# A change to a kernel

A Trainium2 kernel in Tile. Each change is traced through the code before it is run; then its result is given, and at the end why.

## The inputs

From the reference program:

~~~python
D_MODEL = 1024
BATCH = 1
SEQ = 512
DEPTH = 1
HG_HEADS = 4
HG_DK = 128
HG_DV = 128
HG_WIDTH = HG_HEADS * HG_DK
HG_CHUNK = 64
DA_HEADS = 4
DA_HEAD = 64
DA_VDIM = 2 * DA_HEAD
DA_QK_WIDTH = DA_HEADS * 2 * DA_HEAD
DA_WIDTH = DA_HEADS * DA_VDIM
Q_BLOCK = 128
ROPE_THETA = 10000.0
N_GROUPS = 4
EXPERTS_PER_GROUP = 8
N_EXPERTS = N_GROUPS * EXPERTS_PER_GROUP
TOP_K = 2
D_FF_EXPERT = 512
MOE_BLOCK = 128
EPS = 1e-6
IN_COLS = 4 * HG_WIDTH + 2 * DA_QK_WIDTH + DA_WIDTH + 2 * D_MODEL
N_MEM = 256
RMS_EPS = 1e-6
RW_HEADS = 8
RW_HEAD_DIM = 64
RW_WIDTH = RW_HEADS * RW_HEAD_DIM
RW_DECAY_LORA = 64
RW_AAA_LORA = 64
RW_GATE_LORA = 128
RW_GN_EPS = 64e-5
DSA_HEADS = 8
DSA_HEAD_DIM = 64
DSA_WIDTH = DSA_HEADS * DSA_HEAD_DIM
DSA_KV_RANK = 128
IDX_HEADS = 4
IDX_DIM = 64
IDX_TOPK_MAX = 256
X_HEADS = 4
X_HEAD_DIM = 256
X_WIDTH = X_HEADS * X_HEAD_DIM
N_EXPERTS_2 = N_GROUPS * EXPERTS_PER_GROUP
TOP_K_INNER = 2
D_EXPERT = 512
MOE_BLOCK_2 = 256
RW_COLS = sum(RW_SIZES)
def setup_inputs(seed=0):
    out = dict(first_inputs(seed))
    for name, value in second_inputs(seed + 1).items():
        if name != "x":
            out[name + "_2"] = value
    return out
def setup_inputs(seed=0):
    import zlib
    import numpy as np
    out = dict(_drawn_inputs(seed))
    spreads = {}
    factors = {'rw_w2_2': 5.525,
     'rw_a0_2': 3.102,
     'rw_k_k_2': 4.039,
     'rw_k_a_2': 3.235,
     'rw_ln_w_2': 3.67,
     'rw_ln_b_2': 5.35,
     'kv_norm_2': 5.374,
     'b_gate_2': 8.0,
     'norm_cross_2': 6.153,
     'norm_mem_2': 7.185,
     'b_router_g_2': 50.6,
     'b_router_e_2': 31.152,
     'norm_final_2': 7.755,
     'norm_ffn_2': 8.0}
    for name, (base, spread) in spreads.items():
        noise = np.random.default_rng([zlib.crc32(name.encode()), seed]).standard_normal(out[name].shape)
        drawn = base * np.exp(spread * noise) if base else spread * noise
        out[name] = jnp.asarray(drawn.astype(out[name].dtype))
    for name, factor in factors.items():
        out[name] = (out[name] * factor).astype(out[name].dtype)
    return out
~~~

## The kernel

This version passes the check below. Parts that the changes do not touch are left out, as marked.

~~~python
from contextlib import ExitStack
import itertools
import math
import numpy as np
import concourse.bass as bass
import concourse.tile as tile
from concourse import mybir
import concourse._compat as _compat
def _quiet(msg, *args, **kwargs):
    pass
_compat.warn_once_per_call_stack = _quiet
_compat.log.warn_once_per_call_stack = _quiet
try:
    bass.log.warn_once_per_call_stack = _quiet
except Exception:
    pass
F32 = mybir.dt.float32
F32R = mybir.dt.float32r
BF = mybir.dt.bfloat16
I32 = mybir.dt.int32
U32 = mybir.dt.uint32
AF = mybir.ActivationFunctionType
ALU = mybir.AluOpType
AX = mybir.AxisListType
PSUM = bass.MemoryType.PSUM
T = 512
# ... lines 27 to 34 stand in the diff
    return [_slots(w, k, n) for n in n_list for k in range(0, w.shape[0] // 128, 4)]
def _blocks256(w, n_list):
    n = w.shape[0] // 128
    a = [w[:, c:c + 256].reshape(n, 128, 256).transpose(1, 0, 2).reshape(128, n * 256)
         for m in n_list for c in (m, m + 256)]
    return a if n == 8 else [np.concatenate(a[i:i + 2], axis=1) for i in range(0, len(a), 2)]
def _cols(v):
    return v.reshape(-1, 128).T
def _router(g, wg, we, bg, be):
    w = np.concatenate([g[wg][0], g[we][0]], axis=1)
    w = np.ascontiguousarray(w.reshape(8, 128, 36).transpose(1, 0, 2).reshape(128, 288))
    return w, np.concatenate([g[bg][0], g[be][0]]).reshape(1, 36)
def _experts(w1, w3, w2):
    out = np.empty((32, 6, 128, 4, 512), np.float32)
    for j, w in enumerate((w1, w3)):
        out[:, 2 * j:2 * j + 2] = w.reshape(32, 2, 4, 128, 512).transpose(0, 1, 3, 2, 4)
    out[:, 4:6] = w2.reshape(32, 4, 128, 2, 512).transpose(0, 3, 2, 1, 4)
    return out.reshape(32, 6, 128, 2048)
def halves(w, a, b):
    return [w[j][:, h * 1024:(h + 1) * 1024] for j in range(a, b) for h in range(2)]
class Pack:
    def __init__(self):
        self.parts, self.at, self.n = [], {}, 0
    def add(self, name, a):
        self.at[name] = (self.n, a.shape[1])
        self.n += a.shape[1]
        self.parts.append(a)
    def array(self):
        return np.ascontiguousarray(np.concatenate(self.parts, axis=1), dtype=np.float32)
def prep(inp):
# ... lines 65 to 88 left out
    misc = np.concatenate([w[:, 1536:1792], w[:, 2432:2688]], axis=1)
    s = _blocks(misc, [0])
    ck = np.concatenate([w[:, 2688:2756], np.zeros((D, 60), np.float32), w[:, 2304:2432]], axis=1)
# ... lines 92 to 111 left out
    A["lora"] = np.concatenate([g["rw_w2_2"][0], g["rw_a2_2"][0]], axis=0)
    A["g2"] = np.ascontiguousarray(g["rw_g2_2"][0])
    wuk = g["w_uk_2"][0].transpose(1, 2, 0).reshape(4, 128, 128).transpose(1, 0, 2).reshape(128, 512)
    A["wukv"] = np.ascontiguousarray(np.concatenate([wuk, g["w_uv_2"][0].reshape(128, 512)], axis=1))
# ... lines 116 to 120 left out
    rope = np.concatenate([cs, cs, -sn, sn], axis=1)
# ... lines 122 to 129 left out
    cm.add("iota", np.tile(np.arange(256, dtype=np.float32)[None], (128, 1)))
    cm.add("tri", (i[:, None] < i[None, :]).astype(np.float32))
    cm.add("pidx", i[:, None].astype(np.float32))
    cm.add("m64", np.tile(64.0 * np.arange(1, 8, dtype=np.float32)[None], (128, 1)))
# ... lines 134 to 137 left out
    m = np.concatenate([i64[None, :] > i64[:, None], i64[None, :] >= i64[:, None]], axis=1).astype(np.float32)
# ... lines 139 to 142 left out
class Net:
    def __init__(self, tc, ins, out, at, dump=None):
        self.tc, self.nc, self.I, self.out, self.at = tc, tc.nc, ins, out, at
        self.dump = dump or {}
        self.es = ExitStack()
        self.pinned, self.late, self.moe_pool = False, None, None
        self.todo, self.ready, self.cur = [], [], []
        self.banks("a0", "a1", "a2", "a3")
    def d(self, name, ap):
        if name in self.dump:
            self.nc.gpsimd.dma_start(self.dump[name], ap)
    def split(self, hi, lo, src, scale=None, lo_eng=None):
        self.nc.scalar.activation(hi, src, AF.Copy)
        (lo_eng or self.nc.vector).tensor_sub(lo, src, hi.bitcast(F32))
    def mm3(self, out, l, r, start, stop):
        mm = self.mm
        mm(out, l[0], r[0], start=start, stop=False)
        mm(out, l[0], r[1], start=False, stop=False)
        mm(out, l[1], r[0], start=False, stop=stop)
    def mm(self, *a, **k):
        i = self.nc.tensor.matmul(*a, **k)
        if self.pinned:
            self.tc.keep_in_program_order(i)
    def persistent(self):
        tc, nc, es = self.tc, self.nc, self.es
        self.P = es.enter_context(tc.tile_pool(name="persist", bufs=1))
        self.ps = es.enter_context(tc.tile_pool(name="ps", bufs=1, space=PSUM))
        P = self.P
        self.acc = P.tile([128, 4, D], F32, name="acc")
        n = sum(v[1] for v in self.at["consts"].values())
        self.cst = P.tile([128, n], F32, name="cst")
        self.dram = es.enter_context(tc.tile_pool(name="dram", bufs=1, space=bass.MemoryType.DRAM))
        self.eps = P.tile([128, 1], F32, name="eps")
        nc.vector.memset(self.eps, 1e-6)
    def c(self, name):
        o, n = self.at["consts"][name]
        return self.cst[:, o:o + n]
    def reset(self, t):
        self.nc.gpsimd.memset(t, 1.0)
        self.nc.gpsimd.memset(t[:, 0:512:64], 0.0)
        return t
    def col(self, t, table, name):
        o, n = self.at[table][name]
        return t[:, o:o + n]
    def bank(self, tag, shape=(128, 512), bufs=1, dt=F32):
        if tag == "a":
            self.nbank = (self.nbank + 1) % len(self.bset)
            tag, bufs = self.bset[self.nbank], 1
        return self.ps.tile(list(shape), dt, name="ps_" + tag, tag=tag, bufs=bufs)
    def banks(self, *tags):
        self.bset, self.nbank = tags, -1
# ... lines 194 to 196 left out
        nc.scalar.activation(out if junk is None else junk, x, AF.Square, accum_out=ss[:, 0:1])
# ... lines 198 to 221 left out
    def _norm_tp(self, xs, gain, hi, lo):
        nc = self.nc
        w = len(xs) * 128
        for k0 in (0, 4):
            banks = [self.bank("a") for _ in range(4)]
            for t, x in enumerate(xs):
                for k, b in enumerate(banks, k0):
                    nc.tensor.transpose(b[:, t * 128:(t + 1) * 128], x[:, k * 128:(k + 1) * 128], self.c("ident"))
            for k, b in enumerate(banks, k0):
# ... lines 231 to 249 left out
    def wslot(self, src, pool, tag="wslot"):
        n = src.shape[1] // 512
        t = pool.tile([128, n, 512], F32, name="wslot", tag=tag)
        self.nc.sync.dma_start(t, src.rearrange("p (k n) -> p k n", k=n))
        return t
    def plan(self, items, first, turn):
        assert not self.todo
        self.todo, self.where = list(items), itertools.chain(first, itertools.cycle(turn))
    def ahead(self, n):
        while self.todo and len(self.ready) < n:
            pool, tag = next(self.where)
            pool = {"late": self.late, "moe": self.moe_pool}.get(pool, pool)
            self.ready.append(self.wslot(self.todo.pop(0), pool, tag))
    def next(self):
        self.ahead(1)
        return self.ready.pop(0)
    def row(self):
# ... lines 267 to 269 left out
        return self.cur.pop(0)
    def dense(self, *a, **k):
        for _ in self.dense_steps(*a, **k):
            pass
    def dense_steps(self, nk, act, mode, evac, wk, split_bufs=4, nt=4, pre="d", pool=()):
        nc = self.nc
        banks = [self.bank(pre + str(j)) for j in range(4 if mode == "T" else nt)]
        for k in range(nk):
# ... lines 278 to 283 left out
            ah, al = [a[k] if isinstance(a, list) else a[:, k, :] for a in act]
            for j, b in enumerate(banks):
                c = slice(j * 128, (j + 1) * 128)
# ... lines 287 to 291 left out
        for j, b in enumerate(banks):
            evac(j, b)
    def dense256(self, nk, act, evac, wk, split_bufs, tags):
        banks = [self.bank(t) for t in tags]
        for k in range(nk):
# ... lines 297 to 302 left out
            for j, b in enumerate(banks):
                c = slice((k % 2) * 256 + j * 128, (k % 2) * 256 + j * 128 + 128)
                self.mm3(b, (wh[:, c], wl[:, c]), (act[0][:, k, :], act[1][:, k, :]), k == 0, k == nk - 1)
        for j, b in enumerate(banks):
            evac(j, b)
    def dense1(self, rings, late):
        tc, nc, I = self.tc, self.nc, self.I
        es = ExitStack()
        A = es.enter_context(tc.tile_pool(name="d1a", bufs=1))
        ex = ExitStack()
        B = ex.enter_context(tc.tile_pool(name="d1b", bufs=1, side="right"))
        wk = es.enter_context(tc.tile_pool(name="d1w", bufs=1))
        self.plan(halves(I["wd1"], 0, 27), [], [(es.enter_context(tc.tile_pool(name="ring1", bufs=2)), "wslot")])
# ... lines 316 to 318 left out
        big = lambda tag, shape=(128, 4, 512), dt=F32: B.tile(list(shape), dt, name=tag, tag=tag)
# ... lines 320 to 367 left out
        for i in range(2):
            nc.gpsimd.tensor_mul(cc[:, :, i, :], rope[:, :, 0:64], g4[:, 0, i][:, None, :].broadcast_to([128, 4, 64]))
            nc.gpsimd.tensor_mul(sx[:, :, i, :], rope[:, :, 64:128], g4[:, 1, i][:, None, :].broadcast_to([128, 4, 64]))
# ... lines 371 to 374 left out
        nc.vector.reduce_sum(lm[:, 0:2], lt, axis=AX.X)
# ... lines 376 to 399 left out
        for t in range(4):
            sq = k4([128, 1024])
            nc.gpsimd.tensor_mul(sq, raw[:, t, :], raw[:, t, :])
            nc.vector.reduce_sum(ss[:, t], sq.rearrange("p (i h d) -> p i h d", i=2, h=8), axis=AX.X)
# ... lines 404 to 406 left out
        for t in range(4):
            nv = raw[:, t, :].rearrange("p (i h d) -> p i h d", i=2, h=8)
            nc.vector.tensor_mul(nv, nv, rr[:, t][:, :, :, None].broadcast_to([128, 2, 8, 64]))
            a = k4([128, 2, 8, 64])
            bt = k4([128, 2, 8, 64])
            for i in range(2):
                nc.vector.tensor_mul(a[:, i], nv[:, i], cc[:, t, i][:, None, :].broadcast_to([128, 8, 64]))
                for s in range(2):
                    d0 = slice(s * 32, s * 32 + 32)
                    d1 = slice(32 - s * 32, 64 - s * 32)
                    nc.gpsimd.tensor_mul(bt[:, i, :, d0], nv[:, i, :, d1],
                                         sx[:, t, i, d0][:, None, :].broadcast_to([128, 8, 32]))
# ... lines 419 to 425 left out
        for h in range(4):
            vh = dv[:, :, h * 128:(h + 1) * 128]
            aT = B.tile([128, 4, 512], F32, name="aT", bufs=2)
            for i in range(4):
                n = (i + 1) * 128
                qs = slice(i * 128, n)
                st = wk.tile([128, 8], F32, name="da_st", bufs=4)
                ps = []
                for m in range(2):
                    r = slice(m * 64, (m + 1) * 64)
# ... lines 436 to 438 left out
                    nc.vector.reduce_max(st[:, m:m + 1], b[:, :n], axis=AX.X)
# ... lines 440 to 443 left out
                    ps.append(pe)
# ... lines 445 to 448 left out
                b = self.bank("a2")
# ... lines 450 to 452 left out
            b = self.bank("a2")
# ... lines 454 to 456 left out
        self.banks("a0", "a1", "a2")
# ... lines 458 to 479 left out
        self.banks("a3")
# ... lines 481 to 496 left out
        for h in range(4):
# ... lines 498 to 501 left out
            nc.vector.tensor_tensor(v4(dr), bh, bh[:, :, 31:32].broadcast_to([128, 8, 64]), op=ALU.subtract)
            nc.vector.tensor_tensor(v4(de), bh, bh[:, :, 63:64].broadcast_to([128, 8, 64]), op=ALU.subtract)
# ... lines 504 to 515 left out
        S = B.tile([128, 4, 128], F32, name="hgS", bufs=2)
        nc.vector.memset(S, 0.0)
        for m in range(4):
            tok = slice(m * 128, (m + 1) * 128)
            b = self.bank("a", (128, 4, 64))
            for h in range(4):
                for p in range(2):
                    c = slice(m * 128 + p * 64, m * 128 + p * 64 + 64)
                    nc.tensor.matmul(b[p * 64:(p + 1) * 64, h, :], krel[:, h, c], qrel[:, h, c], start=True, stop=True)
            sc = k2([128, 4, 64])
            nc.vector.tensor_mul(sc, b, self.c("inc64")[:, None, :].broadcast_to([128, 4, 64]))
# ... lines 527 to 531 left out
            for p in range(2):
                r = slice(p * 64, (p + 1) * 64)
                c = slice(m * 128 + p * 64, m * 128 + p * 64 + 64)
                So = S
                if 2 * m + p < 7:
# ... lines 537 to 539 left out
                    S = B.tile([128, 4, 128], F32, name="hgS", bufs=2)
# ... lines 541 to 596 left out
        ex.close()
# ... lines 598 to 607 left out
    def route_load(self, pool, wr_d, br_d, gain_d):
# ... lines 609 to 621 left out
        nc.vector.tensor_tensor(self.wr, self.wr, self.gain[:, :, None].broadcast_to([128, 8, 36]), op=ALU.mult)
    def warm(self, tag, n, x):
        b = self.bank(tag, (128, 64))
        for _ in range(n):
            self.nc.tensor.matmul(b, self.oneb, x[:, 0:64], start=True, stop=True)
    def route_half(self, i, tmp):
        nc = self.nc
        if i == 0:
            self.lps = self.bank("a3", (128, 4, 36))
            self.banks("a0", "a1", "a2")
        if i:
            xl = self.late.tile([128, 4, 512], F32, name="xl", tag="xg")
# ... lines 634 to 658 left out
    def moe(self, W, ring, memory=False):
        tc, nc = self.tc, self.nc
        es = ExitStack()
        L = es.enter_context(tc.tile_pool(name="moe", bufs=1))
        self.moe_pool = es.enter_context(tc.tile_pool(name="ringm", bufs=NM))
        acc, cm, br, rs, lps, gain = self.acc, self.cm, self.br, self.rs, self.lps, self.gain
        cget = lambda nm: self.col(cm, "constsm", nm)
        ident, iota, pidx = self.c("ident"), cget("iota"), cget("pidx")
# ... lines 667 to 671 left out
        xgs = lambda: self.late.tile([128, 8, 256], F32, name="xg", tag="xg")
# ... lines 673 to 699 left out
        nc.vector.tensor_tensor(ge, iota[:, None, 0:4].broadcast_to([128, 4, 4]),
                                mf[:, :, 0:1].broadcast_to([128, 4, 4]), op=ALU.is_equal)
        nc.vector.tensor_scalar(ge, ge, -1.0, 1.0e30, op0=ALU.add, op1=ALU.mult)
        em = L.tile([128, 4, 32], F32, name="em")
        nc.vector.tensor_tensor(em.rearrange("p t (g e) -> p t g e", g=4),
                                lg[:, :, 4:36].rearrange("p t (g e) -> p t g e", g=4),
                                ge[:, :, :, None].broadcast_to([128, 4, 4, 8]), op=ALU.add)
# ... lines 707 to 711 left out
        nc.vector.tensor_tensor(M, iota[:, None, None, 0:32].broadcast_to([128, 4, 2, 32]),
                                mf[:, :, 0:2][:, :, :, None].broadcast_to([128, 4, 2, 32]), op=ALU.is_equal)
        C = L.tile([128, 4, 32], BF, name="C")
        nc.vector.tensor_add(C, M[:, :, 0, :], M[:, :, 1, :])
        rps = self.bank("d2", (128, 5, 32))
# ... lines 717 to 724 left out
        nc.vector.tensor_tensor(mt, M, rps[:, 0:4, None, :].broadcast_to([128, 4, 2, 32]), op=ALU.mult)
        rk = L.tile([128, 3, 4, 2], F32, name="rk")
        nc.vector.reduce_sum(rk[:, 0], mt, axis=AX.X)
        m64 = cget("m64")
        q7 = L.tile([128, 8, 7], F32, name="q7")
        nc.vector.tensor_tensor(q7, rk[:, 0].rearrange("p t j -> p (t j)")[:, :, None].broadcast_to([128, 8, 7]),
                                m64[:, None, :].broadcast_to([128, 8, 7]), op=ALU.is_ge)
        nc.vector.reduce_sum(rk[:, 1].rearrange("p t j -> p (t j)"), q7, axis=AX.X)
        key = L.tile([128, 4, 2], F32, name="key")
        nc.vector.scalar_tensor_tensor(key, mf[:, :, 0:2], 64.0, rk[:, 0], op0=ALU.mult, op1=ALU.add)
        nc.vector.scalar_tensor_tensor(key, rk[:, 1], 1984.0, key, op0=ALU.mult, op1=ALU.add)
        cnt = L.tile([128, 32], F32, name="cnt")
        nc.vector.tensor_copy(cnt, rps[:, 4, :])
        G = L.tile([128, 4, 2], F32, name="G")
        gm = L.tile([128, 4, 32, 2], F32R, name="gm")
        def weights():
            g2 = L.tile([128, 4, 4], F32, name="ge2")
            nc.vector.tensor_tensor(g2, lg[:, :, 0:4], mv[:, 0, :, 0:1].broadcast_to([128, 4, 4]), op=ALU.subtract)
            nc.scalar.activation(g2, g2, AF.Exp)
            gw = L.tile([128, 8, 4], F32, name="gw")
            nc.vector.reduce_sum(gw[:, 0, :], g2, axis=AX.X)
            nc.vector.reciprocal(gw[:, 1, :], gw[:, 0, :])
            nc.vector.tensor_sub(gw[:, 2, :], mv[:, 1, :, 1], mv[:, 1, :, 0])
            nc.scalar.activation(gw[:, 3, :], gw[:, 2, :], AF.Exp)
            nc.vector.tensor_scalar(gw[:, 4, :], gw[:, 3, :], 1.0, None, op0=ALU.add)
            nc.vector.reciprocal(gw[:, 5, :], gw[:, 4, :])
            nc.vector.tensor_mul(G[:, :, 0], gw[:, 1, :], gw[:, 5, :])
            nc.vector.tensor_mul(G[:, :, 1], G[:, :, 0], gw[:, 3, :])
            nc.vector.tensor_tensor(mt, M, G[:, :, :, None].broadcast_to([128, 4, 2, 32]), op=ALU.mult)
            nc.vector.tensor_add(M[:, :, 0, :], mt[:, :, 0, :], mt[:, :, 1, :])
# ... lines 755 to 761 stand in the diff
                                         start=(t == 0 and i == 0), stop=(t == 3 and i == 1))
                if k % 2:
                    nc.scalar.activation(xg[:, k, :n], b[:, :n], AF.Copy, scale=gain[:, k:k + 1])
                else:
                    nc.vector.tensor_scalar(xg[:, k, :n], b[:, :n], gain[:, k:k + 1], None, op0=ALU.mult)
        def scat(sid):
            S = L.tile([128, 512], F32R, name="S")
# ... lines 769 to 775 stand in the diff
                b = self.bank("d%d" % j)
                for k in range(8):
                    if first and j == 0:
                        first(k)
                    for e, w in enumerate(halves):
                        r = slice(e * m, e * m + m)
                        nc.tensor.matmul(b[r, :], xg[:, k, c0 + e * m:c0 + e * m + m], w(2 * j + k // 4)[:, k % 4, :],
# ... lines 783 to 788 stand in the diff
            b = self.bank("d2", (128, 4, 128))
            for f in range(4):
# ... lines 791 to 800 stand in the diff
                        nc.tensor.matmul(b[r, :], hT[:, f, r], w(4 + n)[:, f, :], start=(f == 0), stop=(f == 3))
                c = slice(n * 512, (n + 1) * 512)
# ... lines 803 to 812 stand in the diff
        def extra():
            sid = L.tile([128, 1], F32, name="x_sid")
            nc.vector.memset(sid, -1.0)
            n = nc.values_load(exi[0:1, 16:17], min_val=0, max_val=15)
            with tc.For_i(0, n):
                e = nc.values_load(exi[0:1, 0:1], min_val=0, max_val=31)
                io = L.tile([128, 128], F32, name="x_io", tag="s1")
                nc.vector.memset(io, -1.0)
                nc.vector.tensor_scalar(io[:, 0:64], iota[:, 0:64], xt[:, 1, 0:1], None, op0=ALU.add)
# ... lines 822 to 828 stand in the diff
                                                   op0=ALU.is_equal, op1=ALU.add)
                    for j in range(2):
                        nc.vector.tensor_scalar(og[:, j, :], io, key[:, t, j:j + 1], G[:, t, j:j + 1],
                                                op0=ALU.is_equal, op1=ALU.mult)
                    nc.vector.tensor_add(og[:, 0, :], og[:, 0, :], og[:, 1, :])
                    nc.tensor.matmul(bg, og[:, 0, :], onec, start=(t == 0), stop=(t == 3))
                gc = L.tile([128, 1], F32, name="gc", bufs=4)
                nc.vector.tensor_copy(gc, bg[:, 0:1])
                xg = xgs()
                gather(oh, 128, xg)
                ws = {}
                def w(i):
                    if i not in ws:
                        ws[i] = self.wslot(W[e, i], ring)
                    return ws[i]
                ffn(xg, 0, [w], lambda: (gc, scat(sid)))
                nc.vector.tensor_copy(xt[:, 2, 0:15], xt[:, 1, 1:16])
                nc.vector.tensor_copy(xt[:, 1, 0:15], xt[:, 2, 0:15])
                nc.vector.tensor_copy(xt[:, 3, 0:15], xt[:, 0, 1:16])
                nc.vector.tensor_copy(xt[:, 0, 0:15], xt[:, 3, 0:15])
                nc.vector.tensor_copy(exi[:, 0:15], xt[:, 3, 0:15])
        def keys_values():
            m32 = xgs()
            nc.scalar.dma_start(m32, self.memd)
            mm = [yys().rearrange("p i (k n) -> p i k n", k=4) for _ in range(2)]
            mh, ml = [m[:, 0] for m in mm], [m[:, 1] for m in mm]
            for g in range(2):
                for q in range(2):
                    c = slice(2 * q, 2 * q + 2)
                    self.split(mh[g][:, c, :], ml[g][:, c, :], m32[:, 4 * g + 2 * q:4 * g + 2 * q + 2, :])
            self.kvd = self.dram.tile([2, 2, 128, 4, 256], F32, name="kvd")
            wo = L.tile([128, 4, 256], F32R, name="oh")
            for v in range(2):
                for i in range(2):
                    banks = [self.bank("a") for _ in range(2)]
                    for k in range(8):
                        raw = self.row()
                        if k % 2:
                            wh, wl = wo[:, 0:2, :].rearrange("p t n -> p (t n)"), wo[:, 2:4, :].rearrange("p t n -> p (t n)")
                        else:
                            wh = L.tile([128, 512], F32R, name="S")
                            wl = L.tile([128, 512], F32R, name="s1")
                        with tc.high_priority():
                            self.split(wh, wl, raw)
                        ah, al = mh[k // 4][:, k % 4, :], ml[k // 4][:, k % 4, :]
                        for j in range(2 if v else 4):
                            c = slice(j * 128, (j + 1) * 128)
                            if v:
                                out, l, r = banks[j], (ah[:, c], al[:, c]), (wh, wl)
                            else:
                                out, l, r = banks[j // 2][:, (j % 2) * 256:(j % 2) * 256 + 256], (wh[:, c], wl[:, c]), (ah, al)
                            first = k == 0 and (v == 1 or j % 2 == 0)
                            nc.tensor.matmul(out, l[0], r[0], start=first, stop=False, skip_group_check=True)
                            nc.tensor.matmul(out, l[0], r[1], start=False, stop=False, skip_group_check=True)
                            nc.tensor.matmul(out, l[1], r[0], start=False, stop=k == 7, skip_group_check=True)
                    o = m32[:, 4 * i:4 * i + 4, :]
                    for j in range(2):
                        nc.scalar.activation(o[:, 2 * j:2 * j + 2, :].rearrange("p k n -> p (k n)"), banks[j], AF.Copy)
# ... lines 887 to 952 stand in the diff
            ws = {}
            def half(e):
                def w(i):
                    while (i, e) not in ws:
                        n = len(ws)
# ... lines 958 to 964 stand in the diff
        return [W[2 * p + e, i] for p in range(16) for i in range(6) for e in range(2)]
    def dense2(self):
        tc, nc, I = self.tc, self.nc, self.I
        es = ExitStack()
        A = es.enter_context(tc.tile_pool(name="d2a", bufs=1))
        wk = es.enter_context(tc.tile_pool(name="d2w", bufs=1))
        self.plan(halves(I["wd2"], 0, 27), [], [(es.enter_context(tc.tile_pool(name="ring2", bufs=2)), "wslot")])
        k2 = lambda shape, dt=F32: wk.tile(shape, dt, name="k2", bufs=4)
        k3 = lambda shape, dt=F32: wk.tile(shape, dt, name="k3", bufs=3)
        big = lambda tag, shape=(128, 4, 512), dt=F32: A.tile(list(shape), dt, name=tag, tag=tag)
        dense = lambda nk, act, mode, evac, pre="d", pool=(): self.dense(nk, act, mode, evac, wk, split_bufs=3, pre=pre, pool=pool)
        ident = self.c("ident")
        n = sum(v[1] for v in self.at["cols2"].values())
        cols = A.tile([128, n], F32, name="cols2")
        nc.scalar.dma_start(cols, I["cols2"])
# ... lines 980 to 1017 left out
        xg = A.tile([128, 512], F32, name="xg")
        def ev_misc(j, b):
            if j < 2:
                shifted((xw, xg)[j], b, 12 + j)
# ... lines 1022 to 1040 left out
        nc.scalar.activation(xg, xg, AF.Tanh, scale=0.5)
# ... lines 1042 to 1045 left out
        for p in range(4):
            pc = slice(p * 128, (p + 1) * 128)
# ... lines 1048 to 1075 left out
        def gram(Gx, ms, s, x):
            w = (x.stop - x.start) * 64
            y = slice(x.start * 64, x.stop * 64)
            n = len(ms)
            bs = [self.bank("a", (128, n, 4, w)) for _ in range(2)]
            for i, m in enumerate(ms):
                for q in range(4):
                    for hp in range(2):
                        r = slice(hp * 64, hp * 64 + 64)
                        for u in range(2):
                            c = 2 * m + u
                            nc.tensor.matmul(bs[hp][u * 64:u * 64 + 64, i, q, :], BK[r, q, c, s, :],
                                             AR[r, q, c, x, :].rearrange("p s n -> p (s n)"), start=True, stop=True)
            for hp in range(2):
                gv = Gx[:, ms[0]:ms[0] + n].rearrange("p m (q e) n -> p m q e n", e=2)[:, :, :, hp, y]
                nc.vector.tensor_tensor(gv, bs[hp], mgram[:, None, None, y].broadcast_to([128, n, 4, w]), op=ALU.mult)
        for m in (0, 2):
            gram(GB, (m, m + 1), 0, slice(0, 1))
# ... lines 1094 to 1104 left out
        for u in range(31):
# ... lines 1106 to 1108 left out
            nc.vector.tensor_tensor(tv, Lsy[:, u, u + 1:32, None].broadcast_to(sh),
                                    Xs[:, 0, u, None, 0:u + 1].broadcast_to(sh), op=ALU.mult)
# ... lines 1111 to 1117 left out
        nc.vector.tensor_scalar(xg, xg, 0.5, 0.5, op0=ALU.mult, op1=ALU.add)
        for p in range(4):
            pc = slice(p * 128, (p + 1) * 128)
# ... lines 1121 to 1132 left out
        for m in range(4):
            gram(GK, (m,), 1, slice(0, 2))
        for m in (0, 2):
            gram(GB, (m, m + 1), 0, slice(1, 2))
        BKt = [big("r"), big("k")]
        for p in range(4):
            for s in range(2):
                sp = k2([128, 512])
                nc.vector.tensor_tensor(v4(sp), BK[:, p, :, s, :], Pc[:, p, :, None].broadcast_to([128, 8, 64]), op=ALU.mult)
# ... lines 1142 to 1155 left out
        b = self.bank("d2")
# ... lines 1157 to 1159 left out
        b = self.bank("d3", (128, 4, 4))
# ... lines 1161 to 1186 left out
        for i in range(1, 4):
            n = (i + 1) * 128
            sc = scs[i]
            for h in range(4):
                r = slice((h % 2) * 64, (h % 2) * 64 + 64)
# ... lines 1192 to 1200 left out
        def select():
            for i in range(1, 4):
# ... lines 1203 to 1206 left out
                for _ in range(16):
# ... lines 1208 to 1210 left out
                nc.vector.tensor_scalar(bias[:, bo[i]:bo[i] + n], sc[:, :n], -2.0e38, NEG, op0=ALU.is_gt, op1=ALU.mult)
# ... lines 1212 to 1224 left out
        for m in range(4):
            for u in range(2):
                lo, up = slice(u * 64, u * 64 + 32), slice(u * 64 + 32, u * 64 + 64)
# ... lines 1228 to 1245 left out
        def some(it, n):
            for _ in range(n):
                next(it, None)
        S = big("S", (128, 2, 4, 128))
        nc.gpsimd.memset(S, 0.0)
        self.pinned = True
        for c in range(8):
            m, u = divmod(c, 2)
            r = slice(u * 64, u * 64 + 64)
            So, Sn = S[:, c % 2], S[:, 1 - c % 2]
            b = self.bank("a", (128, 8, 64))
            for h in range(8):
                self.mm(b[r, h, :], GK[r, m, h, 0:64], Vt[r, m, h * 64:(h + 1) * 64], start=(h == 0), stop=False,
                                 skip_group_check=True)
            if c:
                for q in range(4):
                    self.mm(b[r, 2 * q:2 * q + 2, :].rearrange("p h n -> p (h n)"), AR[:, q, c, 0, :], So[:, q, :],
# ... lines 1263 to 1267 left out
            for h in range(8):
                self.mm(b[r, h, :], Z[r, m, h, :], R[r, h, :], start=True, stop=True)
# ... lines 1270 to 1272 left out
            bs = self.bank("a", (128, 4, 64))
            if c < 7:
                if c:
                    for e in range(2):
                        x = slice(e * 64, e * 64 + 64)
                        nc.gpsimd.tensor_tensor(Sn[x, :, x], So[x, :, x], Pc[x, :, c:c + 1].broadcast_to([64, 4, 64]),
                                                op=ALU.mult)
                for h in range(8):
                    o = bs[(h % 2) * 64:(h % 2) * 64 + 64, h // 2, :]
                    self.mm(o, BKt[1][r, m, h * 64:(h + 1) * 64], Vt[r, m, h * 64:(h + 1) * 64],
                                     start=(h < 2), stop=False, skip_group_check=True)
                for h in range(8):
                    o = bs[(h % 2) * 64:(h % 2) * 64 + 64, h // 2, :]
                    self.mm(o, BKt[0][r, m, h * 64:(h + 1) * 64], U[r, h, :], start=False, stop=False,
                                     skip_group_check=True)
                for e in range(2):
                    x = slice(e * 64, e * 64 + 64)
                    if c:
                        nc.vector.tensor_add(Sn[x, :, x], Sn[x, :, x], bs[x])
                    else:
                        nc.vector.tensor_copy(Sn[x, :, x], bs[x])
            yp = self.bank("a", (128, 4, 64))
            for h in range(8):
                o = yp[(h % 2) * 64:(h % 2) * 64 + 64, h // 2, :]
                self.mm(o, Vt[r, m, h * 64:(h + 1) * 64], GK[r, m, h, 64:128], start=(h < 2), stop=False,
                                 skip_group_check=True)
                self.mm(o, U[r, h, :], GB[r, m, h, 64:128], start=False, stop=False, skip_group_check=True)
            if c:
                for q in range(4):
                    self.mm(yp[:, q, :], So[:, q, :], AR[:, q, c, 1, :], start=False, stop=False,
                                     skip_group_check=True)
            nc.scalar.activation(AR[:, :, c, 1, :], yp, AF.Copy)
            some(others, 1)
            some(select, 4)
        self.pinned = False
        for _ in select:
            pass
        g2w = big("Vt", (128, 512))
        nc.scalar.dma_start(g2w, I["g2"])
# ... lines 1312 to 1326 left out
        for p in range(4):
# ... lines 1328 to 1333 left out
            nc.tensor.matmul(b, g2w[:, p * 128:(p + 1) * 128], xg, start=True, stop=True)
# ... lines 1335 to 1337 left out
        for _ in others:
            pass
        def latent(h):
            r = slice((h % 2) * 64, (h % 2) * 64 + 64)
            b = self.bank(("d2", "a3")[h % 2])
# ... lines 1343 to 1349 left out
        for h in range(8):
            ql = qn
            pT = pTs[:, h % 2]
            bo_ = self.bank("d3")
            for i in range(4):
                n = (i + 1) * 128
                qs = slice(i * 128, n)
                b = self.bank(("d0", "d1", "a2")[turn % 3])
# ... lines 1358 to 1360 left out
                nc.vector.reduce_max(st[:, 0:1], b[:, :n], axis=AX.X)
# ... lines 1362 to 1366 left out
                b = self.bank(("d2", "a3")[turn % 2])
# ... lines 1368 to 1375 left out
            r = slice((h % 2) * 64, (h % 2) * 64 + 64)
            ol = k3([128, 512])
            nc.scalar.activation(ol, bo_, AF.Copy)
            b = self.bank("d2")
# ... lines 1380 to 1383 left out
        for i in range(2, 4):
            for x in range(2):
                self.dense256(8, hT, lambda j, b: ev_g(i, 2 * x + j, b), wk, 3, ("a0", "a1"))
        for i in range(2):
            for x in range(2):
# ... lines 1389 to 1391 left out
                self.dense256(4, ya, ev_a, wk, 3, ("a0", "a1"))
# ... lines 1393 to 1413 left out
    def cross(self, rings, late):
        tc, nc, I = self.tc, self.nc, self.I
# ... lines 1416 to 1418 left out
        ex = ExitStack()
        B = ex.enter_context(tc.tile_pool(name="xb", bufs=1, side="right"))
# ... lines 1421 to 1440 left out
        for i in range(2):
            self.dense(8, hT, "T", lambda j, b: nc.scalar.activation(qx[:, 4 * i + j, :], b, AF.Copy), A, split_bufs=3)
            oT.append(A.tile([128, 2, 4, 512], F32R, name="oT%d" % i, tag="hT0" if i else "oT"))
            for h in range(2 * i, 2 * i + 2):
                pT = B.tile([128, 2, 512], F32, name="xpT", bufs=2)
                for g in range(2):
                    b = self.bank("a0", (128, 2, 256))
# ... lines 1448 to 1452 left out
                    nc.vector.reduce_max(st[:, 0, :], b, axis=AX.X)
# ... lines 1454 to 1459 left out
                    nc.vector.tensor_tensor(pe, pe, st[:, 3, :, None].broadcast_to([128, 2, 256]), op=ALU.mult)
                    b = self.bank("a1", (128, 2, 256))
# ... lines 1462 to 1472 left out
        ex.close()
# ... lines 1474 to 1483 left out
        tc, nc, I = self.tc, self.nc, self.I
# ... lines 1485 to 1499 left out
def net(tc, I, out, at, dump=None):
    N = Net(tc, I, out, at, dump)
    N.persistent()
    def rings(es, n, table, name, first, mid=[]):
        pre = es.enter_context(tc.tile_pool(name="route", bufs=1, side="right"))
# ... lines 1505 to 1509 left out
        k = len(first)
        z, yy, xg, m = ("late", "wslot"), ("late", "yy"), ("late", "xg"), ("moe", "wslot")
        seq = [x] * 2 + [y] * NRING
        if k == 3:
            seq += [yy] * 2 + [z] * 2 + [x] * 2 + [y] + [xg] + [m] * NM
            turn = [y] * (NRING - 1) + [z] * 2 + [x] * 2 + [y] + [m] * NM
        else:
            seq += [z] * 2 + [x] * 2 + [y] + [yy] * 2 + [y] * 5 + [xg] + [m] * NM
            turn = [y] + [z] * 2 + [x] * 2 + [y] * (NRING - 1) + [m] * NM
        N.plan(first + w[:12 * KVP] + mid + w[12 * KVP:], seq, turn)
        r.append(x[0])
    def late(es):
        N.late = es.enter_context(tc.tile_pool(name="late", bufs=2, side="right"))
    es, r = ExitStack(), []
    N.dense1(lambda first: rings(es, 1, "cols1", "norm_moe", first, [I["wd2"][j] for j in range(27, 35)]),
             lambda: late(es))
    N.d("x1", N.acc)
    N.moe(I["wm1"], r.pop(), True)
    es.close()
    N.banks("a0", "a1", "a2", "a3")
# ... lines 1530 to 1533 left out
    N.cross(lambda first: rings(es, 2, "cols2", "norm_ffn_2", first), lambda: late(es))
    N.d("h2", N.acc)
    N.moe(I["wm2"], r.pop())
# ... lines 1537 to 1542 left out
def kernel(**inputs):
# ... lines 1544 to 1546 left out
    at = A.pop("_at")
    nc = _bacc.Bacc("TRN2", target_bir_lowering=False, num_devices=1)
    I = {}
# ... lines 1550 to 1553 left out
        I[name] = nc.dram_tensor("in_%s_dram" % name, a.shape, mybir.dt.from_np(a.dtype), kind="ExternalInput").ap()
# ... lines 1555 to 1559 left out
~~~

## The check

Each version is built for the chip and then run in the instruction-level simulator with its race detector on. The run must end, and the outputs must be finite and agree with the reference within bounds. A version can fail by a data race, a semaphore race, a deadlock, NaN or inf, wrong values, a read of memory that it has not written, or a refusal by the build. The simulator fills memory that was never written with NaN and refuses most reads of bytes that still belong to an earlier tile. Tile gives a tile its slot at its first write; tiles of one tag take their slots in the order in which the code first writes them, while other ready work may be reordered; a deadlock over slots is found when the kernel is built.

## Change 1, to the kernel above

~~~diff
--- before.py
+++ after.py
@@ -27,8 +27,8 @@
 D = 1024
 NEG = -1.0e30
 NRING = 7
-KVP = 9
-NM = 1
+KVP = 8
+NM = 2
 def _slots(w, k0, n0):
     return w[k0 * 128:(k0 + 4) * 128, n0:n0 + 512].reshape(4, 128, 512).transpose(1, 0, 2).reshape(128, 2048)
 def _blocks(w, n_list):
@@ -755,7 +755,7 @@
             self.split(gm[:, :, :, 0], gm[:, :, :, 1], M[:, :, 0, :])
         def gather(oh, n, xg, ks=range(8)):
             for k in ks:
-                b = self.bank("a", bufs=4)
+                b = self.bank(("d3", "a3")[k % 2])
                 for t in range(4):
                     for i in range(2):
                         nc.tensor.matmul(b[:, :n], xs[i][:, t, k * 128:(k + 1) * 128], oh[:, t, :n],
@@ -769,7 +769,7 @@
             nc.vector.tensor_scalar(S, krow[:, 0, :], sid, None, op0=ALU.is_equal)
             nc.vector.scalar_tensor_tensor(S, krow[:, 1, :], sid, S.bitcast(F32), op0=ALU.is_equal, op1=ALU.add)
             return S
-        def ffn(xg, c0, halves, rest, first=None):
+        def ffn(xg, c0, halves, rest, first=None, fill=lambda n: None):
             m = 128 // len(halves)
             hb = []
             for j in range(2):
@@ -783,6 +783,7 @@
                                          start=(k == 0), stop=(k == 7))
                 hb.append(b)
             gcol, S = rest()
+            fill(2)
             s1 = L.tile([128, 512], F32, name="s1")
             nc.scalar.activation(s1, hb[0], AF.Silu)
             nc.vector.tensor_mul(s1, hb[1], s1)
@@ -791,10 +792,11 @@
                 nc.tensor.transpose(b[:, f, :], s1[:, f * 128:(f + 1) * 128], ident)
             hT = L.tile([128, 4, 128], F32, name="hidT")
             nc.scalar.activation(hT, b, AF.Copy)
+            fill(1)
             yy = yys()
             y = [yy[:, i, :] for i in range(2)]
             for n in range(2):
-                b = self.bank("a", bufs=4)
+                b = self.bank("a")
                 for f in range(4):
                     for e, w in enumerate(halves):
                         r = slice(e * m, e * m + m)
@@ -803,10 +805,11 @@
                 nc.scalar.activation(y[0][:, c], b, AF.Copy, scale=gcol)
                 nc.vector.scalar_tensor_tensor(y[1][:, c], b, gcol, y[0][:, c].bitcast(F32),
                                                op0=ALU.mult, op1=ALU.subtract)
+            fill(1)
             for n in range(2):
                 c = slice(n * 512, (n + 1) * 512)
                 for t in range(4):
-                    b = self.bank("a", bufs=4)
+                    b = self.bank("a")
                     for i in range(2):
                         nc.tensor.matmul(b, S[:, t * 128:(t + 1) * 128], y[i][:, c], start=(i == 0), stop=(i == 1))
                     nc.vector.tensor_add(acc[:, t, c], acc[:, t, c], b)
@@ -822,7 +825,7 @@
                 nc.vector.tensor_add(sid[0:64], pidx[0:64], xt[0:64, 1, 0:1])
                 oh = L.tile([128, 4, 256], F32R, name="oh")
                 og = L.tile([128, 2, 128], F32, name="x_og", tag="hidT")
-                bg = self.bank("d3", (128, 2))
+                bg = self.bank("d2", (128, 2))
                 for t in range(4):
                     nc.vector.tensor_scalar(oh[:, t, 0:128], io, key[:, t, 0:1], None, op0=ALU.is_equal)
                     nc.vector.scalar_tensor_tensor(oh[:, t, 0:128], io, key[:, t, 1:2], oh[:, t, 0:128].bitcast(F32),
@@ -887,66 +890,66 @@
                     nc.scalar.dma_start(self.kvd[v, i], o)
         krow = L.tile([128, 2, 512], F32, name="krow", tag="krow")
         gcs = []
+        def blocks():
+            ex = L.tile([128, 4, 32], F32, name="ex")
+            e7 = L.tile([128, 32, 16], F32, name="e7", tag="oh")
+            nc.vector.tensor_tensor(e7[:, :, 0:7], cnt[:, :, None].broadcast_to([128, 32, 7]),
+                                    m64[:, None, :].broadcast_to([128, 32, 7]), op=ALU.is_gt)
+            nc.vector.reduce_sum(ex[:, 0, :], e7[:, :, 0:7], axis=AX.X)
+            nc.vector.memset(ex[:, 1, :], 1.0)
+            nc.vector.tensor_tensor_scan(ex[:, 2, :], ex[:, 1, :], ex[:, 0, :], 0.0, op0=ALU.mult, op1=ALU.add)
+            xt = L.tile([128, 4, 16], F32, name="xt")
+            i16 = iota[:, 0:16]
+            e8 = e7.rearrange("p e i -> p (e i)").rearrange("p (i e) -> p i e", e=32)
+            nc.vector.tensor_tensor(e8, i16[:, :, None].broadcast_to([128, 16, 32]),
+                                    ex[:, 2, None, :].broadcast_to([128, 16, 32]), op=ALU.is_ge)
+            nc.vector.reduce_sum(xt[:, 0, :], e8, axis=AX.X)
+            nc.vector.tensor_tensor(e8, e8, ex[:, 0, None, :].broadcast_to([128, 16, 32]), op=ALU.mult)
+            nc.vector.reduce_sum(xt[:, 1, :], e8, axis=AX.X)
+            nc.vector.tensor_sub(xt[:, 1, :], i16, xt[:, 1, :])
+            nc.vector.tensor_scalar(xt[:, 1, :], xt[:, 1, :], 2048.0, 2048.0, op0=ALU.mult, op1=ALU.add)
+            nc.vector.scalar_tensor_tensor(xt[:, 1, :], xt[:, 0, :], 64.0, xt[:, 1, :], op0=ALU.mult, op1=ALU.add)
+            nc.vector.tensor_scalar(xt[:, 0, :], xt[:, 0, :], 31.0, None, op0=ALU.min)
+            exi = L.tile([128, 17], I32, name="exi")
+            nc.vector.tensor_copy(exi[:, 0:16], xt[:, 0, :])
+            nc.vector.tensor_copy(exi[:, 16:17], ex[:, 2, 31:32])
+            return xt, exi
+        def onehot(p):
+            kq = L.tile([128, 4, 2], F32, name="kq", bufs=2)
+            nc.vector.tensor_scalar(kq, key, -128.0 * p, None, op0=ALU.add)
+            oh = L.tile([128, 4, 256], F32R, name="oh")
+            for t in range(4):
+                nc.vector.tensor_scalar(oh[:, t, :], iota[:, 0:256], kq[:, t, 0:1], None, op0=ALU.is_equal)
+                nc.vector.scalar_tensor_tensor(oh[:, t, :], iota[:, 0:256], kq[:, t, 1:2], oh[:, t, :].bitcast(F32),
+                                               op0=ALU.is_equal, op1=ALU.add)
+            return oh
+        def gates(oh, p):
+            for q in range(2):
+                b = self.bank("d2", (128, 2, 2))
+                for t in range(4):
+                    e = 2 * (p + q)
+                    nc.tensor.matmul(b.rearrange("p e i -> p (e i)"), oh[:, t, q * 128:q * 128 + 128],
+                                     gm[:, t, e:e + 2, :].rearrange("p e i -> p (e i)"), start=(t == 0), stop=(t == 3))
+                gc = L.tile([128, 1], F32, name="gc", bufs=4)
+                for e in range(2):
+                    r = slice(e * 64, e * 64 + 64)
+                    nc.vector.reduce_sum(gc[r], b[r, e, :], axis=AX.X)
+                gcs.append(gc)
+        self.banks("a0", "a1", "a2")
+        oh, xg, xg2 = onehot(0), xgs(), None
         for p in range(16):
-            if p == 0:
-                self.banks("a0", "a1", "a2", "a3")
-            if p == KVP and memory:
-                keys_values()
-            if p == 2:
-                ex = L.tile([128, 4, 32], F32, name="ex")
-                e7 = L.tile([128, 32, 16], F32, name="e7", tag="oh")
-                nc.vector.tensor_tensor(e7[:, :, 0:7], cnt[:, :, None].broadcast_to([128, 32, 7]),
-                                        m64[:, None, :].broadcast_to([128, 32, 7]), op=ALU.is_gt)
-                nc.vector.reduce_sum(ex[:, 0, :], e7[:, :, 0:7], axis=AX.X)
-                nc.vector.memset(ex[:, 1, :], 1.0)
-                nc.vector.tensor_tensor_scan(ex[:, 2, :], ex[:, 1, :], ex[:, 0, :], 0.0, op0=ALU.mult, op1=ALU.add)
-                xt = L.tile([128, 4, 16], F32, name="xt")
-                i16 = iota[:, 0:16]
-                e8 = e7.rearrange("p e i -> p (e i)").rearrange("p (i e) -> p i e", e=32)
-                nc.vector.tensor_tensor(e8, i16[:, :, None].broadcast_to([128, 16, 32]),
-                                        ex[:, 2, None, :].broadcast_to([128, 16, 32]), op=ALU.is_ge)
-                nc.vector.reduce_sum(xt[:, 0, :], e8, axis=AX.X)
-                nc.vector.tensor_tensor(e8, e8, ex[:, 0, None, :].broadcast_to([128, 16, 32]), op=ALU.mult)
-                nc.vector.reduce_sum(xt[:, 1, :], e8, axis=AX.X)
-                nc.vector.tensor_sub(xt[:, 1, :], i16, xt[:, 1, :])
-                nc.vector.tensor_scalar(xt[:, 1, :], xt[:, 1, :], 2048.0, 2048.0, op0=ALU.mult, op1=ALU.add)
-                nc.vector.scalar_tensor_tensor(xt[:, 1, :], xt[:, 0, :], 64.0, xt[:, 1, :], op0=ALU.mult, op1=ALU.add)
-                nc.vector.tensor_scalar(xt[:, 0, :], xt[:, 0, :], 31.0, None, op0=ALU.min)
-                exi = L.tile([128, 17], I32, name="exi")
-                nc.vector.tensor_copy(exi[:, 0:16], xt[:, 0, :])
-                nc.vector.tensor_copy(exi[:, 16:17], ex[:, 2, 31:32])
-            if p % 2 == 0:
-                kq = L.tile([128, 4, 2], F32, name="kq", bufs=2)
-                nc.vector.tensor_scalar(kq, key, -128.0 * p, None, op0=ALU.add)
-                oh = L.tile([128, 4, 256], F32R, name="oh")
-                for t in range(4):
-                    nc.vector.tensor_scalar(oh[:, t, :], iota[:, 0:256], kq[:, t, 0:1], None, op0=ALU.is_equal)
-                    nc.vector.scalar_tensor_tensor(oh[:, t, :], iota[:, 0:256], kq[:, t, 1:2], oh[:, t, :].bitcast(F32),
-                                                   op0=ALU.is_equal, op1=ALU.add)
-                xg = xgs()
-                if p:
-                    gather(oh, 256, xg)
-            c0 = (p % 2) * 128
             def rest():
+                nonlocal oh
                 if p == 0:
                     weights()
                     for j in range(2):
-                        b = self.bank("a", bufs=4)
+                        b = self.bank("a")
                         for t in range(4):
                             nc.tensor.transpose(b[:, t * 128:(t + 1) * 128], key[:, t, j:j + 1].to_broadcast([128, 128]), ident)
                         nc.scalar.activation(krow[:, j, :], b, AF.Copy)
-                if p % 2 == 0:
-                    for q in range(2):
-                        b = self.bank("d3", (128, 2, 2))
-                        for t in range(4):
-                            e = 2 * (p + q)
-                            nc.tensor.matmul(b.rearrange("p e i -> p (e i)"), oh[:, t, q * 128:q * 128 + 128],
-                                             gm[:, t, e:e + 2, :].rearrange("p e i -> p (e i)"), start=(t == 0), stop=(t == 3))
-                        gc = L.tile([128, 1], F32, name="gc", bufs=4)
-                        for e in range(2):
-                            r = slice(e * 64, e * 64 + 64)
-                            nc.vector.reduce_sum(gc[r], b[r, e, :], axis=AX.X)
-                        gcs.append(gc)
+                    gates(oh, 0)
+                    oh = onehot(2)
+                    gates(oh, 2)
                 sid = L.tile([128, 1], F32, name="sid", bufs=2)
                 nc.vector.tensor_scalar(sid, pidx, 128.0 * p, None, op0=ALU.add)
                 return gcs.pop(0), scat(sid)
@@ -958,7 +961,21 @@
                         ws[n // 2, n % 2] = self.next()
                     return ws[i, e]
                 return w
-            ffn(xg, c0, [half(0), half(1)], rest, None if p else lambda k: gather(oh, 256, xg, (k,)))
+            def fill(n):
+                for _ in range(n if p < 14 else 0):
+                    gather(oh, 256, xg2, (units.pop(0),))
+            if p % 2 == 0:
+                if p:
+                    xg = xg2
+                xg2, units = None if p == 14 else xgs(), list(range(8))
+            ffn(xg, (p % 2) * 128, [half(0), half(1)], rest, None if p else lambda k: gather(oh, 256, xg, (k,)), fill)
+            if p == 1:
+                xt, exi = blocks()
+            if p == KVP - 1 and memory:
+                keys_values()
+            if p % 2 and p < 13:
+                oh = onehot(p + 3)
+                gates(oh, p + 3)
         extra()
         es.close()
     def pairs(self, W):
~~~

### Trace

1. Hunks in order.
- Constants: `KVP` 9→8, `NM` 1→2. These move the `mid` rows in the plan, and the pool `ringm` (8 KiB per partition per slot) gains one slot.
- `gather`: PSUM tag "a" becomes "d3"/"a3" by `k % 2`.
- `ffn`: a `fill` hook with calls of 2, 1 and 1; y and scatter banks keep tag "a".
- `extra`: `bg` moves from d3 to d2.
- `blocks`, `onehot` and `gates` are factored out; gates use d2. The bank set becomes a0, a1, a2.
- `rest` at p=0 makes gates 0, `onehot(2)` and gates 2.
- Tail: `xg2` is gathered ahead in units; `blocks` runs after p=1, `keys_values` after p=KVP-1, `onehot(p+3)` after odd p<13.

2. Does the weight order still match its consumer? The plan is `first + w[:12 * KVP] + mid + w[12 * KVP:]`. Each p takes 6×2 = 12 slots through `half`, so p=0..7 takes 96 = 12·8. `keys_values` then runs at the end of p=7, before p=8 asks for slot 96. It reads 2·2·8 = 32 rows; `mid` is `wd2` 27..34, 8 items of four 512-wide rows. The counts agree. The second `moe` has `mid=[]` and `memory=False`.

3. Bank tags: eight tags, a0..a3 and d0..d3, one 2 KiB bank each. At p=0, `first(k)` gathers into d3, a3, d3, ... while d0 accumulates; evacuation is vector for even k and scalar for odd k. `self.lps` sat in a3. Its last reads are in left-out lines before the loop, where `lg` is formed; no printed line after them names `lps`. A gather's first write therefore waits for that release. `self.banks("a0", "a1", "a2")` keeps "a" off a3. `rps` in d2 is last read into `mt` and `cnt`, both before the loop, so gates may take d2.

4. d2 inside one `ffn`: gates run in `rest` (p=0 only), then the four transposes into d2, then the `hT` copy. For odd p the gates follow the whole `ffn`. Each d2 tile is read before the next is written, and nothing holds d2 while waiting for another d2. `bg` in `extra` is copied to `gc` before that iteration's `ffn` takes d2. All of these are ordered by the tag.

5. `oh` (one slot). onehot(0) is read by the gathers inside j=0 of p=0 and by `gates(oh, 0)`; then `oh = onehot(2)` through `nonlocal`. `fill(2)` follows `rest()`, so it sees onehot(2). Units 0..3 run in p=0 and 4..7 in p=1, for 2+1+1 each. After p=1, `e7` (tag oh) and then onehot(4) take the slot. A middle trip: p=5 ends with onehot(8); p=6 and p=7 gather it; then `wo` (tag oh) in `keys_values`, then onehot(10). Last: p=11 makes onehot(14), p=12 and 13 gather it, and p=14 and 15 fill nothing because of `p < 14`. All eight columns of every `xg2` are written before p+2 reads it.

6. Gate columns: p=0 pushes four (pairs 0..3) with bufs=4. After p=1, two are popped and two pushed into the slots of gc 0 and 1, whose readers are the y evacuations of p=0 and 1. At p=11 `gates(oh, 14)` reads `gm` at e=28..31, the end of 32. Sixteen pushes meet sixteen pops. `gm` is written in `weights()`, called first in `rest`.

7. `xg` tag in `late`, two slots. Users: `xl`, one weight slot from the plan's `[xg]`, then p=0's `xg`, then `xg2`. Where does that weight fall? For k=3 the entries before it are 2+7+2+2+2+1 = 16, so MoE weight 13: p=1, i=0, e=1.
Question: can `xg2` deadlock against it? If the weight is created ahead of the loop, the order is xl (A), weight (B), xg (A), xg2 (B). `xg2`'s first evacuation waits until p=1's j=0 matmuls have read the weight. Those matmuls need d0, xg and weights, not `xg2`; the held gathers occupy only d3 and a3, and other ready PE work may pass. No cycle.

8. The other order: if weight 13 were created only at p=1's `w(0)`, then xg=A, xg2=B, and the weight would wait for xg, which p=1 reads with that very weight, a cycle. `next` asks only `self.ahead(1)`, so the deciding thing is an `ahead(n)` call in left-out lines. The seq supports an early one: after `first` is consumed, x2, y7, yy2, z2 and xg make exactly 14 prefetched slots before `moe_pool` exists, and `ahead` takes a count greater than one for just that. Left unresolved by the printed lines, but leaning to the early order.

9. Later xg turns: at p=6 xg2(8) takes one slot; `m32` at the end of p=7 takes xg(6)'s, whose readers are p=6 and 7. p=8's xg2 waits for `m32`'s four output DMAs, which depend on nothing later. That closes. In `extra`, one `xg` per trip.

10. Ring: the turn ends in `[m] * NM`, and m follows xg in both sequences, so slots recur in consumption order. Space: +8 KiB for `ringm` on each partition; the totals of persist, route, late and the rings stand in left-out lines, so no sum can be formed.

11. Operands and names: `gather` evacuations are by ScalarE and VectorE, legal on PSUM; matmul outputs stay ≤512 fp32 in one bank as the Trainium skill's PSUM page requires. `xt, exi` are bound at p=1 before `extra()` reads them; `blocks` reads `cnt` and `m64`, both set earlier. A gather group opens and closes in its own bank, so no `first_mm` clears another group.

12. Weighing: counts, gate order, one-hot lifetimes and banks all close. The riskiest new access is `xg2`'s early write in the shared xg tag; it closes if the plan's weight is placed ahead, as the 14-slot sequence suggests. Space is the other open point. The forecast is a pass, with a slot deadlock as the first alternative.

Verdict before the run: it passes the check (chance of passing: 64 in 100).

### Result

The version deadlocked.

~~~text
DeadlockException: Deadlock detected!
Tile wslot_4558 (needed by I-4559, InstDMACopy from kernel.py::253) is waiting for a slot of tag 'wslot' (without tag= or offset=, a tile's tag is its name) of pool 'ringm' (bufs=2); all of that tag's slots are held by wslot_4341, wslot_4344.
Tile wslot_4332 (needed by I-4333, InstDMACopy from kernel.py::253) is waiting for a slot of tag 'xg' of pool 'late' (bufs=2); all of that tag's slots are held by xg_4007, xg_4008.
Tile wslot_4657 (needed by I-4658, InstDMACopy from kernel.py::253) is waiting for a slot of tag 'wslot' (without tag= or offset=, a tile's tag is its name) of pool 'late' (bufs=2); all of that tag's slots are held by wslot_4440, wslot_4443.
Tile wslot_4714 (needed by I-4715, InstDMACopy from kernel.py::253) is waiting for a slot of tag 'wslot' (without tag= or offset=, a tile's tag is its name) of pool 'ringx' (bufs=2); all of that tag's slots are held by wslot_4543, wslot_4546.
Tile S_4594 (needed by I-4595, InstTensorScalarPtr from kernel.py::769) is waiting for a slot of tag 'S' (without tag= or offset=, a tile's tag is its name) of pool 'moe' (bufs=1); all of that tag's slots are held by S_4380.
Tile sid_4956 (needed by I-4957, InstTensorScalarPtr from kernel.py::954) is waiting for a slot of tag 'sid' (without tag= or offset=, a tile's tag is its name) of pool 'moe' (bufs=2); all of that tag's slots are held by sid_4592, sid_4760.
Tile wslot_4639 (needed by I-4640, InstDMACopy from kernel.py::253) is waiting for a slot of tag 'wslot' (without tag= or offset=, a tile's tag is its name) of pool 'ringy' (bufs=7); all of that tag's slots are held by wslot_4329, wslot_4425, wslot_4428, wslot_4555, wslot_4571, wslot_4580, wslot_4583.
Tile ps_d0_4542 (needed by I-4545, InstMatmult from kernel.py::782) is waiting for a slot of tag 'd0' of pool 'ps' (bufs=1); all of that tag's slots are held by ps_d0_4328.
[cut]
~~~

## Trying a fix

Step 8's order. wslot_4332 is weight 13, first asked for by p=1's w(0) beside ps_d0_4328; the xg tag's slots are xg_4007 and xg_4008, p=0's xg and xg2. The plan must place no weight there; both seq branches carry [xg], so both lose it.

~~~diff
--- before.py
+++ after.py
@@ -1526,11 +1526,11 @@
         w = N.pairs(I["wm%d" % n])
         k = len(first)
-        z, yy, xg, m = ("late", "wslot"), ("late", "yy"), ("late", "xg"), ("moe", "wslot")
+        z, yy, m = ("late", "wslot"), ("late", "yy"), ("moe", "wslot")
         seq = [x] * 2 + [y] * NRING
         if k == 3:
-            seq += [yy] * 2 + [z] * 2 + [x] * 2 + [y] + [xg] + [m] * NM
+            seq += [yy] * 2 + [z] * 2 + [x] * 2 + [y] + [m] * NM
             turn = [y] * (NRING - 1) + [z] * 2 + [x] * 2 + [y] + [m] * NM
         else:
-            seq += [z] * 2 + [x] * 2 + [y] + [yy] * 2 + [y] * 5 + [xg] + [m] * NM
+            seq += [z] * 2 + [x] * 2 + [y] + [yy] * 2 + [y] * 5 + [m] * NM
             turn = [y] + [z] * 2 + [x] * 2 + [y] * (NRING - 1) + [m] * NM
         N.plan(first + w[:12 * KVP] + mid + w[12 * KVP:], seq, turn)
~~~

With k=3, weights 13 and 14 go to ringm and 15 to 20 reuse the ringy slots of weights 0 to 5. Every reuse follows an earlier reader, and xg2 shares its tag with no later weight. The other m, S, d0 and ring waits in the message follow from p=1's blocked matmul. Two risks remain: the left-out space totals with the second ringm slot, and a fault in later trips that this deadlock hid. A pass is more likely than not. Chance of passing: 77 in 100.

The patched version passed the check.

The pass confirms the cause and, for both uses of the plan, the slot order and space with two `ringm` slots. The patch cures the fault; the weight ring gives up one slot borrowed from the gather tag, and the early gathers stay. "The plan must place no weight there" is stronger than the message shows: by step 7's argument a weight first written ahead of `xg` and `xg2` closes no cycle, though that order was not run. The message shows the fault in the `k == 3` branch only. In the other branch the place of the `[xg]` weight depends on the length of `first`, which stands in left-out lines, so the run does not show that this `[xg]` had to go. The patched version was not run on a chip.

## Why change 1 failed

The deciding rule, from the check's statement, is that tiles of one tag are first written in code order, so a later tile cannot take a slot ahead of an earlier one. Before the change, the second `xgs()` came at p=2, after the weights that p=1 asks for. The weight could then take the tag's other slot and be read while only one gather tile was live. After the change `xg` and `xg2` hold both slots when weight 13 is asked for. `xg` is released only after p=1's matmuls, and those need weight 13.

On a chip. The build stops while the instructions are being ordered, so no program exists and nothing reaches a chip.

The trace in hindsight. Step 8 wrote down the real cycle and then set it aside as "leaning to the early order". The only demand printed for the weights is `next`, with `self.ahead(1)`, which creates weight 13 when p=1 asks for it. Step 7's list of the tag's users puts the weight before p=0's `xg`, which is false: the message shows `xg` and `xg2` in the slots and the weight waiting. Its finding of no cycle rests on a prefetch that no printed line makes. Taking the printed order, xg, xg2, weight, against two slots would have led to a forecast of the deadlock.

Step 8's count of 14 is right, but it shows only that 14 slots could be filled before `moe_pool` exists, not that any call fills them ahead of the loop.

To carry over. When a change moves a tile's first write within a tag that other tiles share, list that tag's first writes in code order against its slot count, and check that no tile waits for a slot whose release needs that same tile. Take the point of a ring tile's first write from the call that makes it, here `ahead(1)`; where lines are left out, do not assume an earlier call that none of the printed lines makes.
